# A change to a kernel

A Trainium2 kernel in Tile for eight cores. Each change is traced through the code before it is run; then its result is given, and at the end why.

## The inputs

From the reference program:

~~~python
D_MODEL = 1024
BATCH = 1
SEQ = 512
DEPTH = 2
HEAD_DIM = 64
A_Q_HEADS = 8
A_KV_HEADS = 2
A_GROUP = A_Q_HEADS // A_KV_HEADS
A_WINDOW = 128
A_BLOCK = 128
B_HEADS = 8
GRID_W = 64
NA_KH = 8
NA_KW = 16
RET_HEADS = 8
RET_DK = D_MODEL // RET_HEADS
RET_DV = 2 * D_MODEL // RET_HEADS
RET_CHUNK = 128
D_FF = 4 * D_MODEL
N_EVEN = (DEPTH + 1) // 2
N_ODD = DEPTH // 2
EVEN_SPLITS = (A_Q_HEADS * HEAD_DIM, A_KV_HEADS * HEAD_DIM, A_KV_HEADS * HEAD_DIM,
               B_HEADS * HEAD_DIM, B_HEADS * HEAD_DIM, B_HEADS * HEAD_DIM)
EVEN_IN = sum(EVEN_SPLITS)
EVEN_MIX = (A_Q_HEADS + B_HEADS) * HEAD_DIM
ODD_SPLITS = (RET_HEADS * RET_DK, RET_HEADS * RET_DK, RET_HEADS * RET_DV, RET_HEADS * RET_DV)
ODD_IN = sum(ODD_SPLITS)
ODD_MIX = RET_HEADS * RET_DV
RMS_EPS = 1e-6
GN_EPS = 1e-5
kernel_name = 'hybrid_swa_natten_retention_encoder'
_drawn_inputs = setup_float32
def setup_float32(seed: int = 0) -> dict:
    key = jax.random.key(0)
    ks = jax.random.split(key, 20)
    f32 = jnp.float32
    def nrm(k, shape, scale):
        return jax.random.normal(k, shape, f32) * scale
    def gain(k, shape):
        return 1.0 + 0.02 * jax.random.normal(k, shape, f32)
    hr = jnp.arange(RET_HEADS, dtype=f32)
    gamma = 1.0 - 2.0 ** (-5.0 - hr)
    base_logit = jnp.log(gamma) - jnp.log1p(-gamma)
    return {
        'x': nrm(ks[0], (BATCH, SEQ, D_MODEL), 1.0),
        'attn_norm_e': gain(ks[1], (N_EVEN, D_MODEL)),
        'w_in_e': nrm(ks[2], (N_EVEN, D_MODEL, EVEN_IN), D_MODEL ** -0.5),
        'q_norm_a': gain(ks[3], (N_EVEN, HEAD_DIM)),
        'k_norm_a': gain(ks[4], (N_EVEN, HEAD_DIM)),
        'sink_a': nrm(ks[5], (N_EVEN, A_Q_HEADS), 0.5),
        'q_norm_b': gain(ks[6], (N_EVEN, HEAD_DIM)),
        'k_norm_b': gain(ks[7], (N_EVEN, HEAD_DIM)),
        'rpb_b': nrm(ks[8], (N_EVEN, B_HEADS, 2 * NA_KH - 1, 2 * NA_KW - 1), 0.02),
        'w_out_e': nrm(ks[9], (N_EVEN, EVEN_MIX, D_MODEL), EVEN_MIX ** -0.5),
        'ret_norm_o': gain(ks[10], (N_ODD, D_MODEL)),
        'w_in_o': nrm(ks[11], (N_ODD, D_MODEL, ODD_IN), D_MODEL ** -0.5),
        'decay_fwd_o': base_logit[None] + nrm(ks[12], (N_ODD, RET_HEADS), 0.05),
        'decay_bwd_o': base_logit[None] + nrm(ks[13], (N_ODD, RET_HEADS), 0.05),
        'ret_gn_o': gain(ks[14], (N_ODD, ODD_MIX)),
        'w_out_o': nrm(ks[15], (N_ODD, ODD_MIX, D_MODEL), ODD_MIX ** -0.5),
        'mlp_norm': gain(ks[16], (DEPTH, D_MODEL)),
        'w_mlp_in': nrm(ks[17], (DEPTH, D_MODEL, D_FF), D_MODEL ** -0.5),
        'w_mlp_out': nrm(ks[18], (DEPTH, D_FF, D_MODEL), D_FF ** -0.5),
    }
def setup_float32(seed=0):
    import zlib
    import numpy as np
    out = dict(_drawn_inputs(seed))
    spreads = {}
    factors = {'attn_norm_e': 6.672,
     'q_norm_a': 8.0,
     'k_norm_a': 8.0,
     'sink_a': 8.0,
     'q_norm_b': 8.0,
     'k_norm_b': 8.0,
     'rpb_b': 8.0,
     'ret_norm_o': 3.334,
     'ret_gn_o': 22.415,
     'mlp_norm': 7.427}
    for name, (base, spread) in spreads.items():
        noise = np.random.default_rng([zlib.crc32(name.encode()), seed]).standard_normal(out[name].shape)
        drawn = base * np.exp(spread * noise) if base else spread * noise
        out[name] = __import__('jax').numpy.asarray(drawn.astype(out[name].dtype))
    for name, factor in factors.items():
        out[name] = (out[name] * factor).astype(out[name].dtype)
    return out
def setup_inputs():
    return {k: jnp.asarray(v).astype(jnp.bfloat16) for k, v in setup_float32(0).items()}
~~~

## The kernel

This version passes the check below.

~~~python
import math
import ml_dtypes
import numpy as np
import concourse.bass as bass
from concourse import mybir
BF = mybir.dt.bfloat16
FH = mybir.dt.float16
F32 = mybir.dt.float32
AF = mybir.ActivationFunctionType
OP = mybir.AluOpType
AX = mybir.AxisListType
GROUP = [list(range(8))]
NEG = -1e30
def input_shard_spec():
    c = ("core_a", "core_b", "hbm")
    return {
        "sink_a": (None, c),
        "rpb_b": (None, c, None, None),
        "decay_fwd_o": (None, c),
        "decay_bwd_o": (None, c),
        "ret_gn_o": (None, c),
        "w_mlp_in": (None, None, c),
        "w_mlp_out": (None, c, None),
        "w_out_o": (None, c, None),
    }
def _tables():
    p = np.arange(128)[:, None]
    rel = np.arange(384)[None, :] - 128 - p
    alibi = np.stack([np.where(np.abs(rel) <= 128, -(2.0 ** -(h + 1)) * np.abs(rel), NEG) for h in range(8)])
    cl = (127 - np.arange(128)) % 16
    masks = []
    for t, w0 in enumerate((0, 8, 24, 32)):
        c = 16 * t + cl
        cs = np.clip(c - 8, 0, 48)
        kc = w0 + np.arange(32)
        ok = (kc[None] >= cs[:, None]) & (kc[None] < cs[:, None] + 16)
        masks.append(np.broadcast_to(np.where(ok, 0.0, NEG)[:, None, :], (128, 8, 32)))
    masks = np.stack(masks, 1).reshape(128, 1024)
    return alibi.astype(ml_dtypes.bfloat16), masks.astype(ml_dtypes.bfloat16)
W0 = (0, 8, 24, 32)
WOFF = (16, 8, 8, 0)
def kernel(tc, ins, outs):
    nc = tc.nc
    alibi_np, masks_np = _tables()
    alibi_d = nc.inline_tensor(alibi_np, name="alibi_d")
    masks_d = nc.inline_tensor(masks_np, name="masks_d")
    rp_d = nc.dram_tensor("rp_scratch", [15, 16, 48], BF)
    x = ins["x"][0]
    out = outs[0][0]
    def after(dma, ins):
        info = mybir.DependencyInfo(mybir.DependencyClass.Sync, mybir.DependencyReason.DATA)
        tc.add_manual_dep(dma.ins, ins.ins.name, info, reason="pace the weight loads")
    sb = tc.sbuf_pool(name="sb", bufs=1)
    wk = tc.sbuf_pool(name="wk", bufs=2)
    pmm = tc.psum_pool(name="pmm", bufs=4)
    ptp = tc.psum_pool(name="ptp", bufs=2)
    pac = tc.psum_pool(name="pac", bufs=2)
    with sb as sb, wk as wk, pmm as pmm, ptp as ptp, pac as pac:
        T = lambda shape, dt, name: sb.tile(shape, dt, name=name)
        early_ctx = tc.sbuf_pool(name="early", bufs=1)
        early = early_ctx.__enter__()
        TE = lambda shape, dt, name: early.tile(shape, dt, name=name)
        mm = lambda: pmm.tile([128, 512], F32, name="mm")
        acc512 = lambda: pac.tile([128, 512], F32, name="ac")
        acc_tile = lambda: acc512()[:, 0:256].rearrange("p (k t) -> p k t", t=32)
        V, S, P, G = nc.vector, nc.scalar, nc.tensor, nc.gpsimd
        act = S.activation
        xs = TE([128, 4, 1024], BF, "xs")
        def load_x(n, eng):
            eng.dma_start(out=xs[:, n, :], in_=x[n * 128:(n + 1) * 128, :])
        load_x(0, nc.sync)
        load_x(2, nc.sync)
        gsA = T([8, 128], BF, "gsA")
        gsQ = T([2, 128], BF, "gsQ")
        gsB = T([26, 128], BF, "gsB")
        rps = T([15, 64], BF, "rps")
        scal = T([128, 3], BF, "scal")
        fold = lambda nm: ins[nm].rearrange("o (k p) -> (o k) p", p=128)
        V.memset(rps[:], 0.0)
        load_x(1, S)
        S.dma_start(out=gsA[:], in_=fold("attn_norm_e"))
        load_x(3, S)
        S.dma_start(out=rps[:, 16:47], in_=ins["rpb_b"][0, 0])
        S.preload_act_table_set("natural_log_exp_and_others")
        sq128 = lambda dt, nm: T([128, 128], dt, nm)
        ident, flip, blk, o1024, o256, identh = (sq128(FH if nm == "identh" else BF, nm)[:] for nm in ("ident", "flip", "blk", "o1024", "o256", "identh"))
        idi = TE([128, 2, 128], F32, "idi")
        G.iota(idi[:, 0], [[1, 128]], base=0, channel_multiplier=-1, allow_small_or_imprecise_dtypes=True)
        G.iota(idi[:, 1], [[1, 128]], base=-127, channel_multiplier=1, allow_small_or_imprecise_dtypes=True)
        pid = nc.sync.partition_id()
        for r0, a, b in ((0, "q_norm_a", "q_norm_b"), (1, "k_norm_a", "k_norm_b")):
            G.dma_start(out=gsQ[r0:r0 + 1, 0:64], in_=ins[a][:, :])
            G.dma_start(out=gsQ[r0:r0 + 1, 64:128], in_=ins[b][:, :])
        kA = TE([128, 512], FH, "kA")
        kB = TE([128, 512], FH, "kB")
        vA = TE([128, 4, 128], BF, "vA")
        vB = TE([128, 8, 128], BF, "vB")
        G.memset(kA[64:128, :], 0.0)
        G.memset(kB[0:64, :], 0.0)
        G.memset(vA[:, :, 64:128], 0.0)
        G.memset(vB[:, :, 0:64], 0.0)
        wrp = TE([128, 8, 48], BF, "wrp")
        base = rp_d[:, :, :]
        win = TE([128, 8, 384], BF, "win")
        w_in = ins["w_in_e"][0].rearrange("(k p) n -> p k n", p=128)
        kv = (pid >> 2) * 64
        def load_win(c):
            for i, off in list(enumerate((pid * 64, 768 + pid * 64, 512 + kv, 1280 + pid * 64, 640 + kv, 1792 + pid * 64)))[2 * c:2 * c + 2]:
                nc.sync.dma_start(out=win[:, :, i * 64:(i + 1) * 64], in_=w_in[:, :, bass.ds(off, 64)])
        load_win(0)
        rwin = bass.AP(rps[:].tensor, rps[:].offset, [rps[:].ap[0], [1, 16], [1, 48]])
        nc.sync.dma_start(out=rp_d[:, :, :], in_=rwin)
        load_win(1)
        load_win(2)
        ali = TE([128, 384], BF, "ali")
        nc.sync.dma_start(out=ali[:], in_=alibi_d[bass.ds(pid, 1), :, :].rearrange("o p n -> (o p) n"))
        nc.sync.dma_start(out=scal[:, 0:1], in_=ins["sink_a"][0:1, 0:1].partition_broadcast(128))
        msk = TE([128, 4, 8, 32], BF, "msk")
        nc.sync.dma_start(out=msk[:], in_=masks_d[:, :].rearrange("p (t r c) -> p t r c", t=4, r=8))
        src = bass.AP(base.tensor, 0, [[48, 128], [768, 8], [1, 48]])
        wrp_dma = nc.sync.dma_start(out=wrp[:], in_=src)
        xo = TE([64, 1024], BF, "xo")
        nc.sync.dma_start(out=xo[:], in_=x[bass.ds(pid * 64, 64), :])
        for i, nm in ((1, "decay_fwd_o"), (2, "decay_bwd_o")):
            nc.sync.dma_start(out=scal[:, i:i + 1], in_=ins[nm][0:1, 0:1].partition_broadcast(128))
        for r0, nr, nm in ((0, 8, "ret_norm_o"), (8, 16, "mlp_norm"), (24, 2, "ret_gn_o")):
            nc.sync.dma_start(out=gsB[r0:r0 + nr, :], in_=fold(nm))
        wo = T([128, 8, 1024], BF, "wo")
        w_oe = ins["w_out_e"][0].rearrange("(g r p) n -> g p r n", g=2, p=64)
        for g in range(2):
            dma = nc.sync.dma_start(out=wo[g * 64:(g + 1) * 64, :, :], in_=w_oe[g])
            after(dma, wrp_dma)
        w1, w2 = [None, None], [None, None]
        def load_mlp(l, w12):
            w1v = w12[:, 0:4, :].rearrange("p a (b n) -> p (a b) n", n=512)
            w2v = w12[:, 4:8, :]
            w1[l] = w1v
            w2[l] = w2v
            s1 = ins["w_mlp_in"][l].rearrange("(k p) n -> p k n", p=128)
            s2 = ins["w_mlp_out"][l].rearrange("(k p) n -> p k n", p=128)
            return [
                *(nc.sync.dma_start(out=w1v[:, 4 * i:4 * i + 4], in_=s1[:, 4 * i:4 * i + 4]) for i in range(2)),
                *(nc.sync.dma_start(out=w2v[:, 2 * i:2 * i + 2], in_=s2[:, 2 * i:2 * i + 2]) for i in range(2)),
            ]
        load_mlp(0, sb.tile([128, 8, 1024], BF, name="w12a", tag="w12a"))
        wio_b = T([128, 8, 768], BF, "wio")
        w_io = ins["w_in_o"][0].rearrange("(k p) n -> p k n", p=128)
        woo = T([128, 2, 1024], BF, "woo")
        def load_wio(c0, n, off):
            return nc.sync.dma_start(out=wio_b[:, :, c0:c0 + n], in_=w_io[:, :, bass.ds(off, n)])
        load_wio(0, 128, pid * 128)
        load_wio(128, 128, 1024 + pid * 128)
        load0 = [
            load_wio(256, 256, 2048 + pid * 256),
            load_wio(512, 256, 4096 + pid * 256),
            nc.sync.dma_start(out=woo[:], in_=ins["w_out_o"][0].rearrange("(c p) n -> p c n", p=128)),
        ]
        part = [T([128, 8, 8, 32], BF, f"part{h}") for h in range(2)]
        prec = [T([128, 8, 8, 32], BF, f"prec{h}") for h in range(2)]
        oa = [T([128, 8, 32], BF, f"oa{h}") for h in range(2)]
        orc = [T([128, 8, 32], BF, f"orc{h}") for h in range(2)]
        o2 = [T([128, 2, 256], BF, f"o2{h}") for h in range(2)]
        xg = [[T([128, 8, 32], FH if a == 1 else BF, f"xg{a}{h}") for h in range(2)] for a in range(2)]
        xga = [[T([128, 8, 8, 32], FH if a == 1 else BF, f"xga{a}{h}") for h in range(2)] for a in range(2)]
        fo = T([64, 1024], BF, "fo")
        class Ctx:
            pass
        C = Ctx()
        def open_cc(shared):
            C.ctx = tc.collective(replica_groups=GROUP, shared_outs=shared, sems=16)
            C.cc = C.ctx.__enter__()
            C.sems = list(C.cc.sems)
        def close_cc():
            C.ctx.__exit__(None, None, None)
        open_cc([s[:] for s in (*prec, *orc, *xga[0], *xga[1])])
        def a2a(dst, src, pat):
            s = C.sems.pop(0)
            inc = C.cc.remote_dma_broadcast_einops(dst, src, remote_sem=s, rearrange=pat)
            C.cc.wait_inc(s, inc, acquire=[dst])
        def gather(dst, src, pat):
            s = C.sems.pop(0)
            inc = C.cc.remote_dma_broadcast_einops(dst, src, remote_sem=s, repeat=pat)
            C.cc.wait_inc(s, inc, acquire=[dst])
        order_ctx = tc.manual_schedule(engines={mybir.EngineType.PE, mybir.EngineType.DVE, mybir.EngineType.Activation})
        order_ctx.__enter__()
        eps6 = T([128, 1], F32, "eps6")
        V.memset(eps6[:], 1e-6)
        V.tensor_scalar(ident, idi[:, 0], 0.0, None, op0=OP.is_equal)
        V.tensor_scalar(identh, idi[:, 0], 0.0, None, op0=OP.is_equal)
        V.tensor_scalar(flip, idi[:, 1], 0.0, None, op0=OP.is_equal)
        V.memset(o1024, 1.0 / 1024)
        V.memset(o256, 1.0 / 256)
        one = T([128, 128], BF, "one")[:]
        V.memset(one, 1.0)
        V.memset(blk, 0.0)
        for i in (0, 64):
            V.memset(blk[i:i + 64, i:i + 64], 1.0 / 64)
        eps5 = T([128, 1], F32, "eps5")
        V.memset(eps5[:], 1e-5)
        c80 = T([128, 1], F32, "c80")
        V.memset(c80[:], 80.0)
        lnk = T([128, 1], F32, "lnk")
        V.memset(lnk[:], -0.5 * math.log(128.0))
        gcA = T([128, 8], F32, "gcA")
        gcQ = T([128, 2], F32, "gcQ")
        gq = T([128, 1], F32, "gq")
        gk = gcQ[:, 1:2]
        gcol = T([128, 26], F32, "gcol")
        def gains(stage, n, dst, mul=1.0):
            gps = ptp.tile([128, 64], BF, name="tp")
            P.transpose(gps[:, 0:n], stage[:], ident[0:n, 0:n])
            V.tensor_scalar(dst[:], gps[:, 0:n], mul, None, op0=OP.mult)
        xT = TE([128, 8, 512], FH, "xT")
        ss = T([128, 4], F32, "ss")
        rs = T([128, 4], F32, "rs")
        E = T([128, 4], F32, "E")
        Eb = T([128, 4], BF, "Eb")
        El = T([128, 4], F32, "El")
        dE = TE([128, 2, 4, 128], BF, "dE")
        gA = gcA[:].unsqueeze(2).to_broadcast([128, 8, 128])
        def x_sq(n):
            junk = wk.tile([128, 1024], BF, name="junk", bufs=1)
            act(junk[:], xs[:, n, :], AF.Square, accum_out=ss[:, n:n + 1])
            G.tensor_scalar(E[:, n:n + 1], ss[:, n:n + 1], 1e-6 / 1024 / 256, 1e-12 / 256, op0=OP.mult, op1=OP.add)
            G.tensor_scalar(dE[:, 0, n, :], ident, E[:, n:n + 1], None, op0=OP.mult)
            G.tensor_copy(Eb[:, n:n + 1], E[:, n:n + 1])
            G.tensor_tensor(El[:, n:n + 1], E[:, n:n + 1], Eb[:, n:n + 1], OP.subtract)
            G.tensor_scalar(dE[:, 1, n, :], ident, El[:, n:n + 1], None, op0=OP.mult)
        def e_bcast(ps, n, stop):
            for i in range(2):
                P.matmul(ps, one, dE[:, i, n, :], start=i == 0, stop=stop and i == 1, skip_group_check=True)
        qT = TE([128, 512], FH, "qT")
        vT = TE([128, 512], BF, "vT")
        hs = lambda hh: slice(256 * hh, 256 * hh + 256)
        pq = [[mm()[:, 0:256] for _ in range(2)] for _ in range(2)]
        sqs, rqs = {}, {}
        def MM(b, hh):
            for k in range(8):
                P.matmul(pq[b][hh], win[:, k, b * 128:(b + 1) * 128], xT[:, k, hs(hh)], start=k == 0, stop=k == 7, skip_group_check=True)
        def SQ(b, hh):
            sqs[b, hh] = wk.tile([128, 256], BF, name="qsq")
            act(sqs[b, hh][:], pq[b][hh], AF.Square)
        def SS(b, hh):
            ms = ptp.tile([128, 256], F32, name="tp")
            for c in range(2):
                e_bcast(ms[:, 128 * c:128 * c + 128], 2 * hh + c, False)
            P.matmul(ms[:], blk, sqs[b, hh][:], start=False, stop=True, skip_group_check=True)
            rqs[b, hh] = (wk.tile([128, 256], F32, name="rq", bufs=4), ms)
        def LE(b, hh):
            rq, ms = rqs[b, hh]
            act(rq[:], ms[:], AF.Ln)
            act(rq[:], rq[:], AF.Exp, scale=-0.5)
        def F(hh, dst, b, r0, r1, g):
            V.scalar_tensor_tensor(dst[r0:r1, hs(hh)], pq[b][hh][r0:r1, :], g[r0:r1, :], rqs[b, hh][0][r0:r1, :], OP.mult, OP.mult)
        FQ = lambda hh: F(hh, qT, 0, 0, 128, gq)
        FA = lambda hh: F(hh, kA, 1, 0, 64, gk)
        FB = lambda hh: F(hh, kB, 1, 64, 128, gk)
        vps = acc512()
        def warm(n):
            ps = mm()[:, 0:128]
            for _ in range(n):
                P.matmul(ps, ident, flip, start=True, stop=True)
        sk, lam, l1 = (T([128, 2], F32, nm) for nm in ("sk", "lam", "l1"))
        nlb = T([128, 1], F32, "nlb")
        def decay1():
            V.tensor_copy(sk[:], scal[:, 1:3])
            V.scalar_tensor_tensor(l1[:], sk[:], -1.0, sk[:], OP.mult, OP.max)
            V.tensor_scalar(lam[:], sk[:], 0.0, None, op0=OP.min)
            act(l1[:], l1[:], AF.Exp, scale=-1.0)
            act(l1[:], l1[:], AF.Ln, bias=1.0)
        def decay2():
            V.tensor_tensor(lam[:], lam[:], l1[:], OP.subtract)
            V.tensor_scalar(nlb[:], lam[:, 1:2], -1.0, None, op0=OP.mult)
        def MV(hh, k0, k1):
            for k in range(k0, k1):
                P.matmul(vps[:, hs(hh)], win[:, k, 256:384], xT[:, k, hs(hh)], start=k == 0, stop=k == 7, skip_group_check=True)
        tps = {}
        def x_t(n):
            tp = tps[n] = ptp.tile([128, 8, 128], BF, name="tp")
            for k in range(8):
                P.transpose(tp[:, k, :], xs[:, n, k * 128:(k + 1) * 128], ident)
        def x_evac(n):
            xc = xT[:, :, n * 128:(n + 1) * 128]
            V.tensor_tensor(xc, tps[n][:], gA, OP.mult)
        rsb = TE([128, 512], F32, "rsb")
        def RSB():
            ps = acc512()
            for n in range(4):
                e_bcast(ps[:, 128 * n:128 * n + 128], n, True)
            act(rsb[:], ps[:], AF.Ln, scale=1e6)
            act(rsb[:], rsb[:], AF.Exp, scale=-0.5)
        gains(gsA, 8, gcA, 1.0 / 16)
        x_sq(0)
        x_sq(1)
        x_sq(2)
        x_sq(3)
        x_t(0)
        x_evac(0)
        x_t(1)
        x_evac(1)
        x_t(2)
        x_evac(2)
        x_t(3)
        x_evac(3)
        MM(0, 0)
        SQ(0, 0)
        MM(0, 1)
        gains(gsQ, 2, gcQ)
        V.tensor_scalar(gq[:], gcQ[:, 0:1], 0.125, None, op0=OP.mult)
        SS(0, 0)
        LE(0, 0)
        SQ(0, 1)
        MM(1, 0)
        FQ(0)
        SS(0, 1)
        SQ(1, 0)
        LE(0, 1)
        MM(1, 1)
        SS(1, 0)
        FQ(1)
        LE(1, 0)
        SQ(1, 1)
        FA(0)
        SS(1, 1)
        LE(1, 1)
        RSB()
        qB = TE([128, 4, 8, 16], FH, "qB")
        G.tensor_copy(qB[:], qT[:].rearrange("p (r t c) -> p t r c", t=4, c=16))
        kBr = kB[:].rearrange("p (r c) -> p r c", c=64)
        acc = [acc_tile() for _ in range(2)]
        started = [False, False]
        tiles = []
        for n in range(4):
            lo, hi = max(0, n - 1), min(4, n + 2)
            N = (hi - lo) * 128
            c0 = (lo - (n - 1)) * 128
            tiles.append(dict(A=True, n=n, lo=lo, N=N, q=qT[:, n * 128:(n + 1) * 128], k=kA[:, lo * 128:hi * 128], bias=[(ident, ali[:, c0:c0 + N])]))
        for t in range(4):
            G.tensor_tensor(msk[:, t], wrp[:, :, WOFF[t]:WOFF[t] + 32], msk[:, t], OP.add)
            bias = [(flip, msk[:, t].rearrange("p r c -> p (r c)"))]
            tiles.append(dict(A=False, t=t, N=256, q=qB[:, t].rearrange("p r c -> p (r c)"), k=kBr[:, :, W0[t]:W0[t] + 32], bias=bias))
        def scores(d):
            N = d["N"]
            n1 = N + 1 if d["A"] else N
            sc = d["sc"] = mm()[:, 0:n1]
            P.matmul(sc[:, 0:N], d["q"], d["k"], start=True, stop=False, skip_group_check=True)
            for perm, b in d["bias"]:
                P.matmul(sc[:, 0:N], perm, b, start=False, stop=False, skip_group_check=True)
            if d["A"]:
                P.matmul(sc[:, N:n1], ident, scal[:, 0:1], start=False, stop=True, skip_group_check=True)
        def soft(d):
            n1 = d["sc"].shape[-1]
            negm = wk.tile([128, 1], F32, name="negm")
            V.tensor_reduce(negm[:], d["sc"], AX.X, OP.max, negate=True)
            d["p"] = wk.tile([128, 400], FH, name="p", bufs=3)
            d["sm"] = wk.tile([128, 1], F32, name="sm")
            act(d["p"][:, 0:n1], d["sc"], AF.Exp, bias=negm[:], accum_out=d["sm"][:])
        def norm_t(d):
            ri = wk.tile([128, 1], F32, name="ri")
            V.reciprocal(ri[:], d["sm"][:])
            dg = wk.tile([128, 128], FH, name="dg")
            V.tensor_scalar(dg[:], identh, ri[:], None, op0=OP.mult)
            J = d["N"] // 128
            tp = d["tp"] = ptp.tile([128, 3, 128], F32, name="tp")
            for j in range(J):
                P.matmul(tp[:, j, :], d["p"][:, j * 128:(j + 1) * 128], dg[:], start=True, stop=True)
        def evac(d, i):
            J = d["N"] // 128
            tp = d["tp"]
            d["pT"] = wk.tile([128, 3, 128], FH, name="pT", bufs=3)
            act(d["pT"][:, 0:J, :], tp[:, 0:J, :], AF.Copy)
        def pv1(h, lhsT, rhs, outap):
            P.matmul(outap, lhsT, rhs, start=not started[h], stop=False, skip_group_check=True)
            started[h] = True
        def pv(d):
            pT = d["pT"]
            if d["A"]:
                n = d["n"]
                for j in range(d["N"] // 128):
                    for h in range(2):
                        pv1(h, vA[:, d["lo"] + j, :], pT[:, j, :].rearrange("p (r c) -> p r c", c=64)[:, :, h * 32:(h + 1) * 32], acc[h][:, 2 * n:2 * n + 2, :])
            else:
                t = d["t"]
                h = t // 2
                for j in range(2):
                    pv1(h, vB[:, t * 2 + j, :], pT[:, j, :], acc[h][:, :, 16 * (t % 2):16 * (t % 2) + 16])
                if t % 2 == 1:
                    V.tensor_copy(oa[h][:], acc[h][:])
                    a2a(orc[h][:], oa[h][:], "R p S f -> S p R f")
        vW = TE([128, 4, 8, 32], BF, "vW")
        di = T([128, 25, 32], F32, "di")
        def extra(i):
            if i == -2:
                MV(0, 0, 8)
            elif i == -1:
                MV(1, 0, 8)
            elif i == 0:
                V.tensor_tensor(vT[:], vps[:], rsb[:], OP.mult)
                vTr = vT[:].rearrange("p (r c) -> p r c", c=64)
                for t in range(4):
                    G.tensor_copy(vW[:, t], vTr[:, :, W0[t]:W0[t] + 32])
                for a in range(4):
                    G.iota(di[a * 32:(a + 1) * 32], [[32, 25], [1, 32]], base=-(64 * a + 288), channel_multiplier=-1, allow_small_or_imprecise_dtypes=True)
                tp = pmm.tile([128, 8, 128], BF, name="vtp", tag="mm")
                for n in range(4):
                    P.transpose(tp[:, n, :], vT[:, n * 128:(n + 1) * 128], ident)
                V.tensor_copy(vA[:, :, 0:64], tp[:, 0:4, 0:64])
            elif i == 2:
                tp = tpv[0] = pmm.tile([128, 8, 128], BF, name="vtp", tag="mm")
                for t in range(4):
                    for hf in range(2):
                        P.transpose(tp[:, t * 2 + hf, :], vW[:, t, 4 * hf:4 * hf + 4, :].rearrange("p r c -> p (r c)"), ident)
            elif i == 3:
                V.tensor_copy(vB[:, :, 64:128], tpv[0][:, :, 64:128])
            elif i == 6:
                gains(gsB, 26, gcol)
                xrp = ptp.tile([128, 8, 64], BF, name="tp")
                for k in range(8):
                    P.transpose(xrp[:, k, :], xo[:, k * 128:(k + 1) * 128], ident[0:64, 0:64])
                act(xr0[:], xrp[:], AF.Copy)
        tpv = [None]
        xr0 = T([128, 8, 64], BF, "xr0")
        for i in range(-2, 10):
            if i + 2 < 8:
                scores(tiles[i + 2])
            if i == -2:
                FA(1)
            if 0 <= i + 1 < 8:
                soft(tiles[i + 1])
            if i == -1:
                FB(1)
            extra(i)
            if i == -1:
                FB(0)
            if 0 <= i < 8:
                norm_t(tiles[i])
            if 0 <= i - 1 < 8:
                evac(tiles[i - 1], i - 1)
            if 0 <= i - 2 < 8:
                pv(tiles[i - 2])
            if i == 5:
                decay1()
        dmat = T([128, 25, 32], BF, "dmat")
        fl = lambda t: t[:].rearrange("p w c -> p (w c)")
        e1 = xs[:].rearrange("p n d -> p (n d)").bitcast(F32)[:, 0:800]
        decay2()
        V.tensor_scalar(e1, fl(di), nlb[:], None, op0=OP.mult)
        V.scalar_tensor_tensor(fl(di), fl(di), lam[:, 0:1], e1, OP.mult, OP.min)
        act(fl(dmat), fl(di), AF.Exp, bias=lnk[:])
        warm(10)
        early_ctx.__exit__(None, None, None)
        late_ctx = tc.sbuf_pool(name="late", bufs=1, reuse_waits="tile")
        late = late_ctx.__enter__()
        w12l = late.tile([128, 8, 1024], BF, name="w12l")
        load1 = load_mlp(1, w12l)
        prec2 = [late.tile([128, 8, 8, 32], BF, name=f"prec2{h}") for h in range(2)]
        xga2 = [late.tile([128, 8, 8, 32], BF, name=f"xga2{h}") for h in range(2)]
        def gb(c0, n=8):
            return gcol[:, c0:c0 + n].unsqueeze(2).to_broadcast([128, n, 32])
        def sqmm(sq):
            ms = ptp.tile([128, 32], F32, name="tp")
            for k in range(8):
                P.matmul(ms[:], o1024, sq[:, k, :], start=k == 0, stop=k == 7)
            ln = wk.tile([128, 32], F32, name="ln")
            act(ln[:], ms[:], AF.Ln, bias=eps6[:])
            return ln
        def rb(r, n=8):
            return r[:].unsqueeze(1).to_broadcast([128, n, 32])
        def r2_of(sq, nm):
            ln = sqmm(sq)
            r2 = T([128, 32], F32, nm)
            act(r2[:], ln[:], AF.Exp, scale=-1.0)
            return r2
        def square(src):
            sq = wk.tile([128, 8, 32], BF, name="osq")
            act(sq[:], src, AF.Square)
            return sq
        marks = {}
        def mlp_in(l, h, X, f, hb):
            ps = mm()[:, 0:256]
            for k in range(8):
                marks[l, h, f] = P.matmul(ps, w1[l][:, k, f * 128:(f + 1) * 128], X[:, :, k, :], start=k == 0, stop=k == 7)
            r = wk.tile([128, 256], F32, name="relu")
            act(r[:], ps, AF.Relu)
            V.tensor_tensor(hb[:, f, :], r[:], r[:], OP.mult)
        def put(h, m, ps, on_act=None):
            dst = part[h][:, :, m, :]
            src = ps.rearrange("p (s t) -> p s t", t=32)
            if m % 2 if on_act is None else on_act:
                act(dst, src, AF.Copy)
            else:
                V.tensor_copy(dst, src)
        def mlp_out(l, h, hb, m):
            ps = mm()[:, 0:256]
            for f in range(4):
                P.matmul(ps, w2[l][:, f, m * 128:(m + 1) * 128], hb[:, f, :], start=f == 0, stop=f == 3)
            put(h, m, ps)
        A2 = "R p S m t -> S p R m t"
        def send(h, m0, m1, pr):
            a2a(pr[h][:, :, m0:m1, :], part[h][:, :, m0:m1, :], A2)
        def part_sum(pr, m0, m1, ps, first=True):
            for r in range(8):
                P.matmul(ps[:, m0:m1, :].rearrange("p k t -> p (k t)"), ident, pr[:, r, m0:m1, :].rearrange("p k t -> p (k t)"), start=first and r == 0, stop=r == 7, skip_group_check=True)
        x1, r2a, x1sq = [None, None], [None, None], [None, None]
        for h in range(2):
            ps = acc_tile()
            P.matmul(ps[:], ident, xr0[:, :, h * 32:(h + 1) * 32], start=True, stop=False, skip_group_check=True)
            for m in range(8):
                for r in range(8):
                    P.matmul(ps[:, m, :], wo[:, r, m * 128:(m + 1) * 128], orc[h][:, r, :], start=False, stop=r == 7, skip_group_check=True)
            V.tensor_tensor(xg[0][h][:], ps, gb(8), OP.mult)
            gather(xga[0][h][:], xg[0][h][:], "R p k t -> S p R k t")
            x1[h] = T([128, 8, 32], F32, f"x1_{h}")
            sq = square(ps[:])
            act(x1[h][:], ps[:], AF.Copy)
            x1sq[h] = sq
        warm(8)
        x2 = [None, None]
        x2sq = [None, None]
        x2s = [None, None]
        def res_mlp(h, xin, r2, pr, nm, sqr):
            xo_ = T([128, 8, 32], F32, nm)
            t1 = wk.tile([128, 8, 32], F32, name="t1")
            sq = wk.tile([128, 8, 32], BF, name="osq")
            pss = [acc_tile() for _ in range(2)]
            for j in range(2):
                part_sum(pr[h], 4 * j, 4 * j + 4, pss[j])
            for j in range(2):
                js = slice(4 * j, 4 * j + 4)
                V.tensor_tensor(t1[:, js], pss[j][:, js], rb(r2, 4), OP.mult)
                V.tensor_tensor(xo_[:, js], t1[:, js], xin[:, js], OP.add)
                act(sq[:, js], xo_[:, js], AF.Square)
            return xo_, sq
        def odd_x2(h):
            x2[h], x2sq[h] = res_mlp(h, x1[h], r2a[h], prec, f"x2_{h}", True)
        def odd_send(h):
            ln = sqmm(x2sq[h])
            r1 = wk.tile([128, 32], F32, name="r1")
            act(r1[:], ln[:], AF.Exp, scale=-0.5)
            t2 = wk.tile([128, 8, 32], F32, name="t2")
            V.tensor_tensor(t2[:], x2[h][:], gb(0), OP.mult)
            V.tensor_tensor(xg[1][h][:], t2[:], rb(r1), OP.mult)
            xhi, xlo = (T([128, 8, 32], BF, f"x{nm}{h}") for nm in ("hi", "lo"))
            G.tensor_copy(xhi[:], x2[h][:])
            G.tensor_tensor(xlo[:], x2[h][:], xhi[:], OP.subtract)
            x2s[h] = (xhi, xlo)
            gather(xga[1][h][:], xg[1][h][:], "R p k t -> S p R k t")
        qo = T([128, 2, 256], BF, "qo")
        ko = T([128, 4, 128], BF, "ko")
        vo = T([128, 4, 256], BF, "vo")
        sg = T([128, 2, 2, 256], BF, "sg")
        Xc = [None, None]
        def odd_copy(h):
            Xc[h] = wk.tile([128, 8, 8, 32], FH, name="Xc", bufs=1)
            for j in range(2):
                rs_ = slice(4 * j, 4 * j + 4)
                V.tensor_copy(Xc[h][:, :, rs_], xga[1][h][:, rs_].rearrange("p r k t -> p k r t"))
        def odd_qk(h, bs=(0, 1)):
            X = xga[1][h]
            for b in bs:
                ps = mm()[:, 0:256]
                for k in range(8):
                    P.matmul(ps, wio_b[:, k, b * 128:(b + 1) * 128], X[:, :, k, :], start=k == 0, stop=k == 7)
                dst = qo[:, h, :] if b == 0 else ko[:, 2 * h:2 * h + 2, :].rearrange("p a t -> p (a t)")
                if (h, b) == (1, 1):
                    V.tensor_copy(dst, ps)
                else:
                    act(dst, ps, AF.Copy)
        def odd_v(h, js=(0, 1)):
            for j in js:
                ps = mm()[:, 0:256]
                for k in range(8):
                    P.matmul(ps, Xc[h][:, k, 4 * j:4 * j + 4, :].rearrange("p r t -> p (r t)"), wio_b[:, k, 256:512], start=k == 0, stop=k == 7)
                vj = wk.tile([128, 256], BF, name="vj")
                nm = wk.tile([128, 1], F32, name="nm")
                act(vj[:], ps, AF.Copy, scale=-1.0 / 256, accum_out=nm[:])
                V.tensor_scalar(vo[:, 2 * h + j, :], ps, nm[:], None, op0=OP.add)
        gps, sig = {}, {}
        def odd_g(h, bs):
            X = xga[1][h]
            if 0 in bs:
                gps[h] = mm()[:].rearrange("p (b t) -> p b t", b=2)
            for b in bs:
                for k in range(8):
                    P.matmul(gps[h][:, b, :], wio_b[:, k, 512 + b * 128:640 + b * 128], X[:, :, k, :], start=k == 0, stop=k == 7, skip_group_check=True)
        def silu(h, bs=slice(0, 2), steps=range(4)):
            if h not in sig:
                sig[h] = wk.tile([128, 2, 256], F32, name="sige")
            e = sig[h][:, bs]
            for s in steps:
                if s == 0:
                    act(e, gps[h][:, bs], AF.Relu, bias=c80[:])
                elif s == 1:
                    act(e, e, AF.Exp, scale=-1.0, bias=c80[:])
                elif s == 2:
                    act(e, e, AF.Ln, bias=1.0)
                else:
                    act(e, e, AF.Exp, scale=-1.0)
        def silu_gate(h, bs=(0, 1)):
            e = sig[h]
            for b in bs:
                V.scalar_tensor_tensor(sg[:, b, h, :], gps[h][:, b, :], gcol[:, 24 + b:25 + b], e[:, b, :], OP.mult, OP.mult)
        hbs = {}
        def hb_tile(l, h):
            hbs[l, h] = wk.tile([128, 4, 256], BF, name="hb")
            return hbs[l, h]
        hb = hb_tile(0, 0)
        for f in range(4):
            mlp_in(0, 0, xga[0][0], f, hb)
        for m in range(8):
            mlp_out(0, 0, hb, m)
            if m == 0:
                r2a[0] = r2_of(x1sq[0], "r2_00")
            if m == 1:
                r2a[1] = r2_of(x1sq[1], "r2_01")
            if m % 4 == 3:
                send(0, m - 3, m + 1, prec)
        hb = hb_tile(0, 1)
        for f in range(4):
            mlp_in(0, 1, xga[0][1], f, hb)
            if f == 2:
                odd_x2(0)
        for m in range(8):
            mlp_out(0, 1, hb, m)
            if m == 1:
                odd_send(0)
            if m % 4 == 3:
                send(1, m - 3, m + 1, prec)
        aTs = [wk.tile([128, 4, 256], BF, name="aT") for _ in range(2)]
        def ret_scores(h, kts):
            aT = aTs[h]
            for kt in kts:
                ps = mm()[:, 0:256]
                P.matmul(ps, ko[:, kt, :], qo[:, h, :], start=True, stop=True)
                w0 = h - kt // 2 - 8 * (kt % 2) + 9
                V.tensor_tensor(aT[:, kt, :].rearrange("p (r c) -> p r c", c=32), ps.rearrange("p (r c) -> p r c", c=32), dmat[:, w0:w0 + 15:2, :], OP.mult)
        odd_qk(0)
        odd_copy(0)
        odd_x2(1)
        odd_v(0, (0,))
        odd_send(1)
        odd_v(0, (1,))
        odd_g(0, (0, 1))
        ret_scores(0, (0, 1))
        silu(0)
        odd_copy(1)
        odd_qk(1, (1,))
        odd_v(1, (0,))
        ret_scores(0, (2, 3))
        silu_gate(0)
        odd_v(1, (1,))
        odd_qk(1, (0,))
        fr = sb.tile([64, 8, 1024], BF, name="fr", tag="w12a")
        close_cc()
        open_cc([*(s[:] for s in (*prec2, *prec, *xga2)), fr[:]])
        ysg, ysq, yps = {}, {}, {}
        def ret_pv(h):
            ps = mm()[:].rearrange("p (b t) -> p b t", b=2)
            for b in range(2):
                for kt in range(4):
                    P.matmul(ps[:, b, :], vo[:, kt, b * 128:(b + 1) * 128], aTs[h][:, kt, :], start=kt == 0, stop=kt == 3, skip_group_check=True)
            ysq[h] = wk.tile([128, 2, 256], BF, name="ysq")
            act(ysq[h][:], ps, AF.Square)
            yps[h] = ps
            if h == 0:
                ret_gate(h)
        def ret_gate(h):
            ysg[h] = wk.tile([128, 2, 256], BF, name="ysg")
            V.tensor_tensor(ysg[h][:], yps[h], sg[:, :, h, :], OP.mult)
        def ret_norm(h, then=None):
            ms = ptp.tile([128, 256], F32, name="tp")
            for b in range(2):
                P.matmul(ms[:], o256, ysq[h][:, b, :], start=b == 0, stop=b == 1)
            rt = wk.tile([128, 256], F32, name="rt")
            act(rt[:], ms[:], AF.Ln, bias=eps5[:])
            act(rt[:], rt[:], AF.Exp, scale=-0.5)
            if then:
                then()
            for b in range(2):
                V.tensor_tensor(o2[h][:, b, :], ysg[h][:, b, :], rt[:], OP.mult)
        def odd_out(h, also=None):
            for m in range(8):
                ps = mm()[:, 0:256]
                for b in range(2):
                    P.matmul(ps, woo[:, b, m * 128:(m + 1) * 128], o2[h][:, b, :], start=b == 0, stop=b == 1)
                put(h, m, ps, m % 2 == 1 if h else m % 4 == 3)
                if also:
                    also(m)
                if m % 4 == 3:
                    send(h, m - 3, m + 1, prec2)
        x3, r2b, x3sq = [None, None], [None, None], [None, None]
        x3ps = {}
        def odd_x3(h, *pieces):
            pss = x3ps.setdefault(h, {})
            for j in pieces:
                pss[j] = acc_tile()
                js = slice(4 * j, 4 * j + 4)
                for i, part2 in enumerate(x2s[h]):
                    P.matmul(pss[j][:, js].rearrange("p k t -> p (k t)"), ident, part2[:, js].rearrange("p k t -> p (k t)"), start=i == 0, stop=False, skip_group_check=True)
                part_sum(prec2[h], 4 * j, 4 * j + 4, pss[j], False)
                V.tensor_tensor(xg[0][h][:, js], pss[j][:, js], gb(16 + 4 * j, 4), OP.mult)
                gather(xga2[h][:, :, js], xg[0][h][:, js], "R p k t -> S p R k t")
        def x3_save(h):
            pss = x3ps[h]
            x3[h] = T([128, 8, 32], F32, f"x3_{h}")
            x3sq[h] = wk.tile([128, 8, 32], BF, name="osq")
            for j in range(2):
                js = slice(4 * j, 4 * j + 4)
                act(x3sq[h][:, js], pss[j][:, js], AF.Square)
                V.tensor_copy(x3[h][:, js], pss[j][:, js])
        def also(m):
            if m % 2 == 0:
                silu(1, steps=(m // 2,))
            if m == 3:
                ret_scores(1, (2, 3))
        ret_pv(0)
        ret_scores(1, (0, 1))
        ret_norm(0)
        odd_g(1, (0, 1))
        odd_out(0, also)
        ret_pv(1)
        silu_gate(1)
        odd_x3(0, 0)
        ret_gate(1)
        ret_norm(1, lambda: odd_x3(0, 1))
        x3_save(0)
        odd_out(1)
        def finish_sum(h, m0, m1):
            ps = acc_tile() if m0 < 6 else mm()[:, 0:256].rearrange("p (k t) -> p k t", t=32)
            part_sum(prec[h], m0, m1, ps)
            return ps
        def finish(h, m0, m1, ps):
            n = m1 - m0
            t1 = wk.tile([128, 6, 32], F32, name="t1f")
            V.tensor_tensor(t1[:, 0:n], ps[:, m0:m1], rb(r2b[h], n), OP.mult)
            xb = wk.tile([128, 6, 32], BF, name="xb")
            V.tensor_tensor(xb[:, 0:n], t1[:, 0:n], x3[h][:, m0:m1], OP.add)
            return xb
        def finish_t(h, m0, m1, xb):
            ho = slice(32 * h, 32 * h + 32)
            n = m1 - m0
            cs = slice(128 * m0, 128 * m1)
            tp = ptp.tile([32, 6, 128], BF, name="tp")
            for k in range(n):
                P.transpose(tp[:, k, :], xb[:, k, :], ident)
            V.tensor_copy(fo[ho, cs], tp[:, 0:n].rearrange("p k f -> p (k f)"))
            gather(fr[ho, :, cs], fo[ho, cs], "R p f -> S p R f")
            nc.sync.dma_start(out=out.rearrange("(r h p) d -> h p r d", h=2, p=32)[h][:, :, cs], in_=fr[ho, :, cs])
        hb = hb_tile(1, 0)
        for f in range(4):
            mlp_in(1, 0, xga2[0], f, hb)
            if f == 3:
                odd_x3(1, 0, 1)
                x3_save(1)
        for m in range(8):
            mlp_out(1, 0, hb, m)
            if m == 1:
                r2b[0] = r2_of(x3sq[0], "r2_10")
            if m == 5:
                r2b[1] = r2_of(x3sq[1], "r2_11")
            if m % 4 == 3:
                send(0, m - 3, m + 1, prec)
        hb = hb_tile(1, 1)
        for f in range(4):
            mlp_in(1, 1, xga2[1], f, hb)
            if f == 1:
                ps0 = finish_sum(0, 0, 4)
            if f == 2:
                ps1 = finish_sum(0, 4, 8)
                xb0 = finish(0, 0, 4, ps0)
            if f == 3:
                xb1 = finish(0, 4, 8, ps1)
                finish_t(0, 0, 4, xb0)
        for m in range(8):
            mlp_out(1, 1, hb, m)
            if m == 1:
                finish_t(0, 4, 8, xb1)
            if m in (5, 7):
                send(1, {5: 0, 7: 6}[m], m + 1, prec)
        ps0 = finish_sum(1, 0, 6)
        ps1 = finish_sum(1, 6, 8)
        finish_t(1, 0, 6, finish(1, 0, 6, ps0))
        finish_t(1, 6, 8, finish(1, 6, 8, ps1))
        close_cc()
        order_ctx.__exit__(None, None, None)
        late_ctx.__exit__(None, None, None)
        for dma, at in zip((*load0, *load1), ((0, 0, 0), (0, 0, 1), (0, 0, 2), (0, 1, 0), (0, 1, 1), (0, 1, 2), (0, 1, 3))):
            after(dma, marks[at])
~~~

## The check

Each version is built for the chip and then run in the instruction-level simulator with its race detector on. The run must end, and the outputs must be finite and agree with the reference within bounds. A version can fail by a data race, a semaphore race, a deadlock, NaN or inf, wrong values, a read of memory that it has not written, or a refusal by the build. The simulator fills memory that was never written with NaN and refuses most reads of bytes that still belong to an earlier tile. Tile gives a tile its slot at its first write; tiles of one tag take their slots in the order in which the code first writes them, while other ready work may be reordered; a deadlock over slots is found when the kernel is built. The race detector takes semaphore waits and drains, with what follows from them, as order. Queue order serves between TensorE's matmuls and transposes, except in the row-tile case below; on another engine it does not order a compute instruction's write after an earlier compute instruction's read, whatever the distance. It also counts as data races, when nothing orders them, two engines on one PSUM bank and 32-partition quadrant, reads included; two matmuls from different row tiles of one tiling mode into one bank and quadrant; and two Pool instructions in which different Q7 cores both read or both write the same 16 partitions, the cores being counted from each operand's start partition. A wait on an engine's compute instruction covers its earlier compute instructions. Most reads of SBUF or PSUM bytes last written under another tensor's name are refused, padding included.

## Change 1, to the kernel above

~~~diff
--- before.py
+++ after.py
@@ -70,6 +70,7 @@
             eng.dma_start(out=xs[:, n, :], in_=x[n * 128:(n + 1) * 128, :])
         load_x(0, nc.sync)
         load_x(2, nc.sync)
+        load_x(3, nc.sync)
         gsA = T([8, 128], BF, "gsA")
         gsQ = T([2, 128], BF, "gsQ")
         gsB = T([26, 128], BF, "gsB")
@@ -77,10 +78,8 @@
         scal = T([128, 3], BF, "scal")
         fold = lambda nm: ins[nm].rearrange("o (k p) -> (o k) p", p=128)
         V.memset(rps[:], 0.0)
+        S.dma_start(out=gsA[:], in_=fold("attn_norm_e"))
         load_x(1, S)
-        S.dma_start(out=gsA[:], in_=fold("attn_norm_e"))
-        load_x(3, S)
-        S.dma_start(out=rps[:, 16:47], in_=ins["rpb_b"][0, 0])
         S.preload_act_table_set("natural_log_exp_and_others")
         sq128 = lambda dt, nm: T([128, 128], dt, nm)
         ident, flip, blk, o1024, o256, identh = (sq128(FH if nm == "identh" else BF, nm)[:] for nm in ("ident", "flip", "blk", "o1024", "o256", "identh"))
@@ -88,6 +87,7 @@
         G.iota(idi[:, 0], [[1, 128]], base=0, channel_multiplier=-1, allow_small_or_imprecise_dtypes=True)
         G.iota(idi[:, 1], [[1, 128]], base=-127, channel_multiplier=1, allow_small_or_imprecise_dtypes=True)
         pid = nc.sync.partition_id()
+        G.dma_start(out=rps[:, 16:47], in_=ins["rpb_b"][0, 0])
         for r0, a, b in ((0, "q_norm_a", "q_norm_b"), (1, "k_norm_a", "k_norm_b")):
             G.dma_start(out=gsQ[r0:r0 + 1, 0:64], in_=ins[a][:, :])
             G.dma_start(out=gsQ[r0:r0 + 1, 64:128], in_=ins[b][:, :])
@@ -221,11 +221,14 @@
         def x_sq(n):
             junk = wk.tile([128, 1024], BF, name="junk", bufs=1)
             act(junk[:], xs[:, n, :], AF.Square, accum_out=ss[:, n:n + 1])
-            G.tensor_scalar(E[:, n:n + 1], ss[:, n:n + 1], 1e-6 / 1024 / 256, 1e-12 / 256, op0=OP.mult, op1=OP.add)
-            G.tensor_scalar(dE[:, 0, n, :], ident, E[:, n:n + 1], None, op0=OP.mult)
-            G.tensor_copy(Eb[:, n:n + 1], E[:, n:n + 1])
-            G.tensor_tensor(El[:, n:n + 1], E[:, n:n + 1], Eb[:, n:n + 1], OP.subtract)
-            G.tensor_scalar(dE[:, 1, n, :], ident, El[:, n:n + 1], None, op0=OP.mult)
+        def x_eps(hh):
+            ns = slice(2 * hh, 2 * hh + 2)
+            V.tensor_scalar(E[:, ns], ss[:, ns], 1e-6 / 1024 / 256, 1e-12 / 256, op0=OP.mult, op1=OP.add)
+            V.tensor_copy(Eb[:, ns], E[:, ns])
+            V.tensor_tensor(El[:, ns], E[:, ns], Eb[:, ns], OP.subtract)
+            for n in (2 * hh, 2 * hh + 1):
+                V.tensor_scalar(dE[:, 0, n, :], ident, E[:, n:n + 1], None, op0=OP.mult)
+                V.tensor_scalar(dE[:, 1, n, :], ident, El[:, n:n + 1], None, op0=OP.mult)
         def e_bcast(ps, n, stop):
             for i in range(2):
                 P.matmul(ps, one, dE[:, i, n, :], start=i == 0, stop=stop and i == 1, skip_group_check=True)
@@ -256,8 +259,8 @@
         FA = lambda hh: F(hh, kA, 1, 0, 64, gk)
         FB = lambda hh: F(hh, kB, 1, 64, 128, gk)
         vps = acc512()
-        def warm(n):
-            ps = mm()[:, 0:128]
+        def warm(n, ps=None):
+            ps = mm()[:, 0:128] if ps is None else ps[:, 0:128]
             for _ in range(n):
                 P.matmul(ps, ident, flip, start=True, stop=True)
         sk, lam, l1 = (T([128, 2], F32, nm) for nm in ("sk", "lam", "l1"))
@@ -289,19 +292,26 @@
                 e_bcast(ps[:, 128 * n:128 * n + 128], n, True)
             act(rsb[:], ps[:], AF.Ln, scale=1e6)
             act(rsb[:], rsb[:], AF.Exp, scale=-0.5)
+        x_t(0)
         gains(gsA, 8, gcA, 1.0 / 16)
         x_sq(0)
         x_sq(1)
         x_sq(2)
         x_sq(3)
-        x_t(0)
+        wps = acc512()
+        warm(2, wps)
         x_evac(0)
         x_t(1)
+        warm(2, wps)
         x_evac(1)
         x_t(2)
+        warm(2, wps)
+        x_eps(0)
         x_evac(2)
         x_t(3)
+        warm(4, wps)
         x_evac(3)
+        x_eps(1)
         MM(0, 0)
         SQ(0, 0)
         MM(0, 1)
@@ -420,9 +430,12 @@
                 act(xr0[:], xrp[:], AF.Copy)
         tpv = [None]
         xr0 = T([128, 8, 64], BF, "xr0")
-        for i in range(-2, 10):
-            if i + 2 < 8:
-                scores(tiles[i + 2])
+        for i in range(-3, 10):
+            if i == -3:
+                scores(tiles[0])
+                continue
+            if i + 3 < 8:
+                scores(tiles[i + 3])
             if i == -2:
                 FA(1)
             if 0 <= i + 1 < 8:
~~~

### Trace

1. Hunks in the diff's order.
 - `load_x(3, nc.sync)` moves the fourth x block to the SP queue.
 - On the scalar queue, gsA now goes before x block 1. The block 3 load and the rps load leave that queue.
 - `G.dma_start(out=rps[:, 16:47], ...)` issues the rps load from the Pool queue.
 - `x_sq` keeps only its Square. `x_eps(hh)` computes E, Eb, El and dE on the Vector engine, two columns at a time.
 - `warm` can take a PSUM tile.
 - `x_t(0)` goes before `gains(gsA...)`. `wps = acc512()` takes a pac tile for four warm groups, and x_eps(0) and x_eps(1) are placed among the evacuations.
 - The attention loop starts at -3 and calls `scores(tiles[i + 3])`, so scores run one trip earlier, in pmm tag "mm" (4 slots).

2. x and gsA loads. Blocks 0, 2 and 3 go on sync and block 1 on scalar, so each block of xs is still loaded exactly once, before the first `act(junk[:], xs[:, n, :]...)` and `P.transpose(... xs[:, n ...])`. gsA is loaded once. Closed.

3. rps. Does anything read it before it is filled? `V.memset(rps[:], 0.0)` covers [15, 64], then the Pool DMA writes columns 16 to 46, and `nc.sync.dma_start(out=rp_d[:, :, :], in_=rwin)` comes later in the code, after load_win(0). rwin spans columns 0 to 62, since 15 + 47 = 62. The tile dependencies memset, DMA, DMA follow code order, and both sides of the load are bf16; a Pool-issued DMA is legal. It stands.

4. x_eps. Who writes ss, and in which columns? x_sq(0..3) write ss columns 0..3 as accumulator outputs on the Scalar engine, all ahead in code order. x_eps(0) reads columns 0:2 and x_eps(1) reads 2:4. Shapes are [128, 2] throughout: E from ss, Eb rounded from E, El = E - Eb. Then dE[:, 0, n] = ident*E and dE[:, 1, n] = ident*El for both n. The two SBUF inputs of the subtract both start at partition 0, so the quadrant hazard in the Trainium skill's page on VectorE does not arise.
 The first reader is SS(0, 0), whose e_bcast takes n = 0 and 1. SS(0, 1) takes 2 and 3. Both follow x_eps(1). The values match the old formula.

5. ptp, two slots. First writes run tp0 (x_t(0)), gps (gains), tp1, tp2, tp3.
 - tp1 needs gps released. Its reader is the V.tensor_scalar of gains, which depends only on work already issued.
 - tp2 needs tp0's slot: x_evac(0), which needs gcA, written by gains before it.
 - tp3 needs x_evac(1).
 On the Vector queue x_eps(0) sits between x_evac(1) and x_evac(2). It waits only on Squares of loaded xs blocks, and those do not wait for PE. There is no cycle.

6. pac, two slots. First writes run wps, the RSB tile, vps (MV(0) at i = -2), acc[0], acc[1]. wps is free after warm(4). The RSB tile is free after its Ln. vps is free after vT at i = 0. acc[0] starts at i = 2. warm writes 128 columns from ident and flip, both written earlier, each with start=True. Nobody reads the result, and only PE touches that bank. No fault here.

7. pmm slots under the deeper lookahead: could PE block for ever? The first four are pq00, pq01, pq10, pq11.
 - i = -3: sc0 needs pq00 free. FQ(0) is already ahead.
 - i = -2: sc1 needs pq01 free. FQ(1) is ahead.
 - i = -1: sc2 finds pq10, pq11, sc0 and sc1 live. It waits for soft(0), or for FB(1) and FB(0), which come later in code but on DVE and ACT. soft(0) needs only scores(0), and FB needs pq, rq from LE(1, *) and gk, all written before the loop. None needs PE work after sc2.
 - i = 0: sc3, then vtp, with sc2 live and sc1 freed by soft(1). That fits.
 - i = 2: sc5 and the second vtp, with sc3 freed by soft(3) and sc4 live. The second vtp stays until i = 3.
 - i = 3: sc4, sc5, vtp and sc6 make exactly four.
 - i = 4: sc7 has room after soft(4). Later trips issue no scores.
 No deadlock over slots.

8. Data of the earlier scores. Is each operand written by the time each trip's scores are traced? The k operand is `kA[:, lo * 128:hi * 128]`.
 - Before the loop, the listing calls FQ(0), FQ(1) and FA(0), which fill all of qT and kA[0:64, 0:256]. The memset fills kA[64:128, :].
 - i = -3: tile 0 has lo=0, hi=2 and reads kA[:, 0:256] and qT[:, 0:128]. All of it is written.
 - i = -2: `scores(tiles[i + 3])` is tile 1, with lo=0, hi=3, N=384, reading kA[:, 0:384]. The next statement is `if i == -2: FA(1)`, and FA(1) is the writer of kA[0:64, 256:512]. So the matmul reads kA[0:64, 256:384] before anything has written those bytes. In the old loop scores(tiles[1]) ran at i = -1, after FA(1).

9. Can the dependency tracking rescue that read? Dependencies follow the order in which code touches the tile. With the read traced first, FA(1) becomes a write after a read and must wait for scores(1). PE is also in manual order. Every schedule therefore reads those 64 x 128 fp16 elements unwritten. kA is a fresh tile in the early pool, whose only earlier writes are the Pool memset of partitions 64:128 and FA(0). K is 128, so partitions 0:64 enter the contraction, and the qT rows facing them are real values rather than zeros. The bytes hold the NaN fill, and score columns 256:384 of tile 1 become NaN.

10. Remaining trips.
 - i = -1: tile 2 reads kA[:, 128:512], after FA(1).
 - i = 0: tile 3 is covered likewise.
 - i = 1: tile 4 is the first B tile and reads kB, qB and msk. FB(1) and FB(0) ran at i = -1, and the qB and msk writes are traced before the loop. Fine.
 - scal column 0 and ali are loaded long before.

11. Weighing. The queue moves, x_eps, the warm tile and the slot counts all hold. One fault is certain on every schedule: scores(tiles[1]) at i = -2 reads kA[0:64, 256:384] one statement ahead of FA(1). The forecast is a failure through a read of memory never written. The NaN that would follow through the max and the exponent is its consequence and ranks second.

Verdict before the run: it reads memory that it has not written, or goes out of bounds (chance of passing: 3 in 100).

### Result

The version read memory that it had not written, or went out of bounds.

~~~text
concourse.bass_interp.WorkerFailure: Worker process crashed during simulation: 1 (exit code 1), 2 (exit code 1), 3 (exit code 1), 4 (exit code 1), 5 (exit code 1), 6 (exit code 1), 7 (exit code 1), 8 (exit code 1)
Worker 1 raised RuntimeError: Attempt to read data for sbuf tensor kA_141 (id: 19) accessed memory that's partially uninitialized
(The other workers' errors are in this exception's `raised`, and on stderr.)
~~~

## Trying a fix

Steps 8 and 9 of the trace already found this. The message's "kA_141", "partially uninitialized", is kA[:, 0:384] in scores(tiles[1]): partitions 0:64 of columns 256:384 await FA(1). A repair must put that write first; deepening the lookahead needs nothing undone.

~~~diff
--- before.py
+++ after.py
@@ -435,8 +435,8 @@
                 scores(tiles[0])
                 continue
+            if i == -2:
+                FA(1)
             if i + 3 < 8:
                 scores(tiles[i + 3])
-            if i == -2:
-                FA(1)
             if 0 <= i + 1 < 8:
                 soft(tiles[i + 1])
~~~

FA(1) needs pq[1][1], rqs[1, 1] and gk, all produced before the loop, so kA is complete when scores(tiles[1]) reads it. The Vector order is unchanged, and tiles 2 to 7 already follow their writers. Tile 2's score takes a fifth pmm tile and waits for soft(0), FB(1) or FB(0), none needing later TensorE work. What remains is a fault elsewhere in the change that the early stop hid, which looks unlikely. Chance of passing: 88 in 100.

The patched version passed the check.

The run confirms that `FA(1)` ahead of `scores(tiles[i + 3])` ends the refused read in the simulator; the patched version was not run on a chip. It is a cure: all that it gives up is tile 1's scores starting ahead of `FA(1)`, and the deeper lookahead stays. A call of `FA(1)` just before the loop would also serve. The forecast's "fifth pmm tile" counts tiles wanted at once; in order of first write it is the seventh.

## Why change 1 failed

The rule is that dependencies follow code order: a write placed after a read must wait for that read, so no schedule could have supplied the keys. Before the change, `FA(1)` stood at i = -2 and tile 1's scores at i = -1. A chip would be harmed too (not run): stale bytes would serve as keys 256 to 383 for queries 128 to 255.

The trace in hindsight. The forecast was right, and by the right cause. Step 8 decided it, by setting tile 1's key range against the `FA(1)` that follows it; step 9 correctly ruled out rescue by dependency tracking. The patched version keeps the queue moves, `x_eps`, the `wps` tile and the deeper score lookahead, so its pass bears out steps 3 to 7 in the build and the simulator: no race and no slot deadlock over ptp, pac or pmm was reported. The NaN that step 9 derives was never reached, since the read itself was refused.

To carry over. When a software-pipelined loop issues a stage one trip earlier, recompute for each early trip the exact operand range read, and check that the statement writing its last part, here the second half of `kA`, still comes earlier in code order.
